# A change to a kernel

A Trainium2 kernel in Tile. Each change is traced through the code before it is run; then its result is given, and at the end why.

## The inputs

From the reference program:

~~~python
D_MODEL = 2048
BATCH = 1
SEQ = 256
DEPTH = 1
EPS = 1e-6
D_MIX = 2 * D_MODEL
CONV_WIDTH = 4
LRU_WIDTH = D_MIX // 2
LRU_HEADS = 16
LRU_HEAD_DIM = LRU_WIDTH // LRU_HEADS
LRU_C = 8.0
SSD_WIDTH = D_MIX - LRU_WIDTH
SSD_HEAD_DIM = 64
SSD_HEADS = SSD_WIDTH // SSD_HEAD_DIM
SSD_GROUPS = 4
HEADS_PER_GROUP = SSD_HEADS // SSD_GROUPS
SSD_STATE = 128
SSD_CHUNK = 128
SSD_GN = SSD_GROUPS * SSD_STATE
XBC_WIDTH = SSD_WIDTH + 2 * SSD_GN
O_LRU_GATE = 0
O_LRU_X = O_LRU_GATE + LRU_WIDTH
O_SSD_Z = O_LRU_X + LRU_WIDTH
O_SSD_XBC = O_SSD_Z + SSD_WIDTH
O_SSD_DT = O_SSD_XBC + XBC_WIDTH
IN_WIDTH = O_SSD_DT + SSD_HEADS
PEER_HEADS = 8
PEER_KEYS = 128
PEER_EXPERTS = PEER_KEYS * PEER_KEYS
PEER_TOPK = 16
PEER_QDIM = 256
PEER_HALF = PEER_QDIM // 2
PEER_BLOCK = 128
kernel_name = "hybrid_rglru_ssd_peer_adaln"
~~~

The reference program's inputs, by name, type and shape:

~~~text
x: float32 [1, 256, 2048]
c: float32 [1, 2048]
w_ada: float32 [1, 2048, 12288]
b_ada: float32 [1, 12288]
norm1_g: float32 [1, 2048]
w_in: float32 [1, 2048, 9248]
lru_conv_w: float32 [1, 4, 2048]
lru_conv_b: float32 [1, 2048]
lru_w_a: float32 [1, 16, 128, 128]
lru_b_a: float32 [1, 16, 128]
lru_w_i: float32 [1, 16, 128, 128]
lru_b_i: float32 [1, 16, 128]
lru_lambda: float32 [1, 2048]
ssd_conv_w: float32 [1, 4, 3072]
ssd_conv_b: float32 [1, 3072]
ssd_dt_bias: float32 [1, 32]
ssd_a_log: float32 [1, 32]
ssd_d: float32 [1, 32]
ssd_norm_g: float32 [1, 2048]
w_out: float32 [1, 4096, 2048]
norm2_g: float32 [1, 2048]
peer_w_q: float32 [1, 2048, 2048]
peer_sub_keys: float32 [1, 8, 2, 128, 128]
peer_u: float32 [1, 16384, 2048]
peer_v: float32 [1, 16384, 2048]
final_norm_g: float32 [2048]
~~~

## The kernel

This version passes the check below. Parts that the changes do not touch are left out, as marked.

~~~python
import math
from contextlib import ExitStack
import concourse.bass as bass
import concourse.tile as tile
from concourse import mybir
from concourse._compat import with_exitstack
# ... lines 7 to 12 stand in the diff
OP = mybir.AluOpType
AX = mybir.AxisListType
T = 256
D = 2048
# ... lines 17 to 26 stand in the diff
for _n, _w in (("c", 16), ("b_ada", 96), ("g1", 16), ("g2", 16), ("lcw", 64), ("lcb", 16),
               ("lba", 16), ("lbi", 16), ("lam", 16), ("scw", 96), ("scb", 24), ("dtb", 1),
               ("alog", 1), ("dsk", 16), ("sng", 16)):
    COLS[_n] = (_off, _w)
# ... lines 31 to 37 stand in the diff
    const = ctx.enter_context(tc.tile_pool(name="const", bufs=1))
    psum = ctx.enter_context(tc.tile_pool(name="psum", bufs=1, space=bass.MemoryType.PSUM))
    wp = ctx.enter_context(tc.tile_pool(name="wp", bufs=1))
    keep = ctx.enter_context(tc.tile_pool(name="keep", bufs=1))
    def bank(n):
        return psum.tile([128, 512], FT, name=f"b{n}")
    def bc(ap, *shape):
        return ap.to_broadcast(list(shape))
    cc = const.tile([128, NCOL], FT, name="cc")
    sp.dma_start(cc, cols)
    def col(name, i=0, n=1):
        o, w = COLS[name]
        return cc[:, o + i:o + i + n]
    ident = const.tile([128, 128], FT, name="ident")
    mask = const.tile([128, 128], FT, name="mask")
    ones = const.tile([128, 128], FT, name="ones")
    epsc = const.tile([128, 1], FT, name="epsc")
    dve.memset(ones, 1.0)
    dve.memset(epsc, EPS)
    pool.affine_select(ident, ones, pattern=[[-1, 128]], compare_op=OP.is_equal, fill=0.0,
                       base=0, channel_multiplier=1)
    pool.affine_select(mask, ones, pattern=[[1, 128]], compare_op=OP.is_ge, fill=0.0,
                       base=0, channel_multiplier=-1)
    items = []
# ... lines 62 to 64 left out
                      for b in range(4)), []) for h in range(2)]
    etiles = [e for e, h in half_in if h == 0]
    for e, h in half_in:
        items.append(w_in[e][:, h * 1024:(h + 1) * 1024])
    korder = list(range(16, 32)) + list(range(16))
    for h in range(2):
        for k in korder:
            items.append(w_out[k * 128:(k + 1) * 128, h * 1024:(h + 1) * 1024])
# ... lines 73 to 94 stand in the diff
        n = st["dma"]
        if n < len(items):
            raws[n] = wp.tile([128, 1024], FT, name="raw", bufs=NRAW)
            sp.dma_start(raws[n], items[n])
            st["dma"] += 1
    def issue_split():
        n = st["split"]
        if n < len(items):
            r = raws.pop(n)
            t = wp.tile([128, 2, 1024], FR, name="hl", bufs=NHL)
            act.activation(t[:, 0], r, AF.Copy)
            dve.tensor_sub(t[:, 1], r, t[:, 0].bitcast(FT))
            hls[n] = t
            st["split"] += 1
            issue_dma()
    def take():
        n = st["use"]
        st["use"] += 1
        return hls.pop(n)
    bg = []
    def bg_step(n=1):
        for _ in range(n):
            if bg:
                bg.pop(0)()
    def softplus(o, x, t):
        dve.scalar_tensor_tensor(t[0], x, -1.0, x, op0=OP.mult, op1=OP.max)
        act.activation(t[0], t[0], AF.Exp, scale=-1.0)
        dve.tensor_scalar(t[1], t[0], 2.0, None, op0=OP.add)
        dve.reciprocal(t[1], t[1])
        dve.tensor_mul(t[0], t[0], t[1])
        dve.tensor_mul(t[1], t[0], t[0])
        dve.tensor_scalar(t[2], t[1], 2.0 / 15, 2.0 / 13, op0=OP.mult, op1=OP.add)
        for d in (11, 9, 7, 5, 3, 1):
            dve.tensor_mul(t[2], t[2], t[1])
            dve.tensor_scalar(t[2], t[2], 2.0 / d, None, op0=OP.add)
        dve.tensor_mul(t[2], t[2], t[0])
        dve.scalar_tensor_tensor(o, x, 0.0, t[2], op0=OP.max, op1=OP.add)
    cact = const.tile([128, 16], FT, name="cact")
# ... lines 133 to 146 stand in the diff
    mod = const.tile([128, 6, 16], FT, name="mod")
    mixs = ExitStack()
    mix = mixs.enter_context(tc.tile_pool(name="mix", bufs=1))
    xx = mix.tile([128, 2, 16, 256], FT, name="xx", tag="Y1")
    for h in range(2):
        sp.dma_start(xx[:, 0, h * 8:(h + 1) * 8, :], xT[:, h * 8:(h + 1) * 8, :])
    p_ss = bank(6)
    for h in range(2):
        for q in range(2):
            s0 = 8 * h + 4 * q
            act.activation(xx[:, 1, s0:s0 + 4, :], xx[:, 0, s0:s0 + 4, :], AF.Square)
    for k in range(16):
        pe.matmul(p_ss[:, :256], ones, xx[:, 1, k, :], start=(k == 0), stop=(k == 15))
    rstd1 = mix.tile([128, 256], FT, name="rstd1", tag="rs")
    act.activation(rstd1, p_ss[:, :256], AF.Sqrt, scale=1.0 / D, bias=epsc)
    dve.reciprocal(rstd1, rstd1)
    for h in range(2):
# ... lines 164 to 205 stand in the diff
    def ada_step(n=1):
        for _ in range(n):
            u = ada["use"]
# ... lines 209 to 214 stand in the diff
            w = adr.pop(u)
            if k == 0:
                ada["acc"] = mix.tile([128, 1024], FT, name="adacc")
                dve.tensor_scalar(ada["acc"], w, cact[:, 0:1], None, op0=OP.mult)
            else:
                a = ada["acc"]
                dve.scalar_tensor_tensor(a, w, cact[:, k:k + 1], a, op0=OP.mult, op1=OP.add)
            ada["use"] += 1
            ada_dma()
            if k == 15:
                a = ada["acc"]
                def fin(a=a, s=s, h=h):
                    p = bank(7)
                    for i in range(8):
                        pe.matmul(p[:, i:i + 1], a[:, i * 128:(i + 1) * 128], ones[:, 0:1],
                                  start=True, stop=True)
                    dve.tensor_add(mod[:, s, 8 * h:8 * h + 8], p[:, :8], col("b_ada", 16 * s + 8 * h, 8))
                fin()
    y_ssd = None
    y_lru = {}
    L = [f"L{i}" for i in range(8)]
    def mm_in(ps):
        for h in range(2):
            w = take()
            for kk in range(8):
                k = 8 * h + kk
                wh = w[:, 0, kk * 128:(kk + 1) * 128]
                wl = w[:, 1, kk * 128:(kk + 1) * 128]
                pe.matmul(ps, wh, hT[:, k, 0, :], start=(k == 0), stop=False)
                pe.matmul(ps, wh, hT[:, k, 1, :], start=False, stop=False)
                pe.matmul(ps, wl, hT[:, k, 0, :], start=False, stop=(k == 15))
            issue_split()
    def conv(o, ps, wname, wi, bcol):
        w = [col(wname, wi * 4 + i) for i in range(4)]
        act.activation(o, ps, AF.Identity, scale=w[3], bias=bcol)
        for d in (1, 2, 3):
            dve.scalar_tensor_tensor(o[:, d:], ps[:, :T - d], w[3 - d], o[:, d:], op0=OP.mult, op1=OP.add)
    def split_to(hi, lo, src):
        act.activation(hi, src, AF.Copy)
        dve.tensor_sub(lo, src, hi.bitcast(FT))
    S = {}
    def dt_evac(ps):
# ... lines 257 to 270 left out
        def cols_step():
            p = bank(6)
            pv = p[:, :160].rearrange("p (a b) -> p a b", a=5)
            for i, src in enumerate((acsp[:32, :128], acsp[:32, 128:], o[:32, :128], o[:32, 128:],
                                     t2[:32, 2, :128])):
                pe.transpose(pv[:, i, :], src, ident[:32, :32])
            S["cols"] = mix.tile([128, 5, 32], FT, name="scols")
            act.activation(S["cols"], pv, AF.Copy)
        bg.append(cols_step)
    def ssd_steps(g):
        h0 = 8 * g
        xs, zs, B, C = S["xs"], S["zs"], S["B"], S["C"]
        M, CE, R = {}, {}, {}
        ctx_ = {}
        def r_pair(m):
            cl = S["cols"]
            b = bank(3 + m % 2)
            rv = b.rearrange("p (h c l) -> p h c l", h=2, c=2)
            for hh in range(2):
                h = h0 + 2 * m + hh
                pe.matmul(b[:, hh * 256:(hh + 1) * 256], bc(ident[:, h:h + 1], 128, 128), S["acs"],
                          start=True, stop=True)
            if m % 2 == 0:
                ctx_["D"] = mix.tile([128, 2, 512], FT, name="Dm", tag=L[3])
            d = ctx_["D"][:, m % 2].rearrange("p (h c l) -> p h c l", h=2, c=2)
            cb = cl[:, 0:2, h0 + 2 * m:h0 + 2 * m + 2].rearrange("p c h -> p h c")
# ... lines 297 to 306 stand in the diff
            for hh in range(2):
                q = slice(hh * 64, hh * 64 + 64)
                hc = slice((2 * m + hh) * 64, (2 * m + hh) * 64 + 64)
                pe.matmul(b[q, 0:128], ctx_["xdt"][:, 0, hc], M[m][:, hh, 0], start=True, stop=True)
                pe.matmul(b[q, 128:256], ctx_["xdt"][:, 1, hc], M[m][:, hh, 1], start=True, stop=False)
                pe.matmul(b[q, 128:256], ctx_["st"][:, hc], CE[m][:, hh], start=False, stop=True)
            if m == 0:
                ctx_["y"] = mix.tile([128, 4, 256], FT, name="yv", tag=L[0])
                ctx_["sq"] = mix.tile([128, 4, 256], FT, name="sqv", tag=L[1])
            y = ctx_["y"][:, m]
            dve.scalar_tensor_tensor(y, xs[m], col("dsk", 4 * g + m), b[:, :256], op0=OP.mult, op1=OP.add)
            pool.tensor_tensor(y, y, zs[m], op=OP.mult)
            act.activation(ctx_["sq"][:, m], y, AF.Square)
        def step_a():
            cl = S["cols"]
            xdt = mix.tile([128, 2, 512], FT, name="xdt", tag=L[2])
            xde_st = mix.tile([128, 2, 512], FT, name="xdest", tag=L[4])
            for c in range(2):
                b = bank(6 + c)
# ... lines 326 to 361 left out
        def step_h():
# ... lines 363 to 365 left out
            rs = mix.tile([128, 256], FT, name="rstd", tag="rs")
            act.activation(rs, b[:, :256], AF.Sqrt, scale=1.0 / 512, bias=epsc)
            dve.reciprocal(rs, rs)
            ctx_["rs"] = rs
        def step_i():
            for m in range(4):
                t = ctx_["sq"][:, m]
                dve.scalar_tensor_tensor(t, ctx_["y"][:, m], col("sng", 4 * g + m), ctx_["rs"],
                                         op0=OP.mult, op1=OP.mult)
                split_to(y_ssd[:, 4 * g + m, 0], y_ssd[:, 4 * g + m, 1], t)
        bg.extend([step_a, step_b, step_c, step_d, step_e, step_f, step_g, step_h, step_i])
    LR = {}
    def lru_gates(b, i):
        h = 4 * b + i
        xc = LR["xc"][:, i]
        def go():
            if i == 0:
                LR.update(a=keep.tile([128, 4, 256], FT, name="X0"),
                          m=keep.tile([128, 4, 256], FT, name="X1"),
                          gx=keep.tile([128, 4, 256], FT, name="X2"))
            w = LR["w"].pop(h)
# ... lines 387 to 423 stand in the diff
    LR["w"] = {}
    def lru_w_load():
        nonlocal nw
        if nw < 16:
            t = mix.tile([128, 2, 128], FT, name="wai", bufs=3)
            sp.dma_start(t, lru_w[nw])
            LR["w"][nw] = t
            nw += 1
    for slot, e in enumerate(etiles):
        p = bank(nmm % 3)
# ... lines 434 to 440 stand in the diff
        elif e >= 48:
            if 64 <= e < 68:
                S["B"] = o = mix.tile([128, 256], FT, name="Bt", tag=L[6])
            elif e >= 68:
                S["C"] = o = mix.tile([128, 256], FT, name="Ct", tag=L[7])
            else:
                i = (e - 48) % 4
                if i == 0:
                    t = mix.tile([128, 4, 256], FT, name="xst", tag="xs")
                    S["xs"] = [t[:, k] for k in range(4)]
                o = S["xs"][i]
            conv(o, ps, "scw", e - 48, col("scb", e - 48))
            act.activation(o, o, AF.Silu)
            if 48 <= e < 64 and (e - 48) % 4 == 3:
                t = mix.tile([128, 4, 256], FT, name="zst", tag="zs")
                S["zs"] = [t[:, k] for k in range(4)]
                ssd_steps((e - 48) // 4)
        elif e >= 32:
            act.activation(S["zs"][(e - 32) % 4], ps, AF.Silu)
        elif e >= 16:
            b, i = divmod(e - 16, 4)
            if e == 16:
                for _ in range(3):
                    lru_w_load()
            if i == 0:
                LR["xc"] = mix.tile([128, 4, 256], FT, name="xct", tag="xs")
            conv(LR["xc"][:, i], ps, "lcw", e - 16, col("lcb", e - 16))
            g = lru_gates(b, i)
            def go2(g=g):
                g()
# ... lines 471 to 484 stand in the diff
        x2[i] = keep.tile([128, 4, 256], FT, name=f"X{i}")
        sp.dma_start(x2[i], xT[:, 4 * i:4 * i + 4, :])
    ssq = None
    for h in range(2):
        ob = [bank(n) for n in ((0, 1, 2, 5) if h == 0 else (3, 4, 6, 7))]
        for n, k in enumerate(korder):
            w = take()
            y = y_ssd[:, k - 16] if k >= 16 else y_lru[k // 2][:, k % 2]
            for d in range(8):
                o = ob[d // 2][:, (d % 2) * 256:(d % 2) * 256 + 256]
                wh = w[:, 0, d * 128:(d + 1) * 128]
                wl = w[:, 1, d * 128:(d + 1) * 128]
                pe.matmul(o, wh, y[:, 0], start=(n == 0 and d % 2 == 0), stop=False, skip_group_check=True)
                pe.matmul(o, wh, y[:, 1], start=False, stop=False, skip_group_check=True)
# ... lines 499 to 509 stand in the diff
                    for i in range(4):
                        x_load(i)
        if h == 0:
            ssq = mix.tile([128, 256], FT, name="ssq", tag="acs")
        else:
            p_ss = bank(0)
            pe.matmul(p_ss[:, :256], ones, ssq, start=True, stop=False)
        for d in range(8):
            k = 8 * h + d
            o = ob[d // 2][:, (d % 2) * 256:(d % 2) * 256 + 256]
            xk = x2[k // 4][:, k % 4]
            dve.scalar_tensor_tensor(xk, o, mod[:, 2, k:k + 1], xk, op0=OP.mult, op1=OP.add)
            sq = mix.tile([128, 256], FT, name="sqo", tag="ri", bufs=2)
            act.activation(sq if (h or d) else ssq, xk, AF.Square)
            if h == 0:
                if d:
                    pool.tensor_tensor(ssq, ssq, sq, op=OP.add)
            else:
                pe.matmul(p_ss[:, :256], ones, sq, start=False, stop=(d == 7))
    rstd2 = mix.tile([128, 256], FT, name="rstd2", tag="rs")
    act.activation(rstd2, p_ss[:, :256], AF.Sqrt, scale=1.0 / D, bias=epsc)
    dve.reciprocal(rstd2, rstd2)
    dve.scalar_tensor_tensor(mod[:, 3], mod[:, 3], 1.0, col("g2", 0, 16), op0=OP.add, op1=OP.mult)
    h2 = keep.tile([128, 16, 2, 256], FR, name="H")
    for k in range(16):
        t = mix.tile([128, 256], FT, name="h2t", tag="ri", bufs=2)
        dve.scalar_tensor_tensor(t, x2[k // 4][:, k % 4], mod[:, 3, k:k + 1], rstd2, op0=OP.mult, op1=OP.mult)
        act.activation(h2[:, k, 0], t, AF.Identity, bias=mod[:, 4, k:k + 1])
        dve.scalar_tensor_tensor(h2[:, k, 1], t, mod[:, 4, k:k + 1], h2[:, k, 0].bitcast(FT),
                                 op0=OP.add, op1=OP.subtract)
    mixs.close()
    pr = ctx.enter_context(tc.tile_pool(name="pr", bufs=1))
    def mm_h2(ps):
        for h in range(2):
            w = take()
            for kk in range(8):
                k = 8 * h + kk
                wh = w[:, 0, kk * 128:(kk + 1) * 128]
                wl = w[:, 1, kk * 128:(kk + 1) * 128]
                pe.matmul(ps, wh, h2[:, k, 0], start=(k == 0), stop=False)
# ... lines 550 to 560 stand in the diff
        def go():
            for tb in range(2):
                b = bank(6 + tb)
                for i in range(4):
                    e = 4 * hq + i
                    pe.matmul(b[:, i * 128:(i + 1) * 128], qT[:, e, tb * 128:(tb + 1) * 128], kT[:, e, :],
                              start=True, stop=True)
                act.activation(sub[tb][:, 4 * hq:4 * hq + 4, :], b.rearrange("p (a b) -> p a b", a=4), AF.Copy)
        return go
    def acc_step(tb, q):
        def go():
            b = bank(tb * 2 + q % 2)
            for i in range(4):
                k = 4 * q + i
                pe.transpose(b[:, i * 128:(i + 1) * 128], x2[k // 4][:, k % 4, tb * 128:(tb + 1) * 128], ident)
            act.activation(acc[tb][:, q * 512:(q + 1) * 512], b, AF.Copy)
        return go
    for e in range(16):
        p = bank(4 + e % 2)
# ... lines 580 to 589 left out
    g2 = [keep.tile([128, 1024], FT, name=f"X{i}") for i in range(2)]
# ... lines 591 to 598 left out
    iota16 = const.tile([128, 128], F16, name="iota16")
    pool.iota(iota, pattern=[[1, 128]], base=0, channel_multiplier=0, allow_small_or_imprecise_dtypes=True)
    pool.iota(iota16, pattern=[[1, 128]], base=0, channel_multiplier=0, allow_small_or_imprecise_dtypes=True)
    iT = pr.tile([128, 256], F16, name="iT")
    jT = pr.tile([128, 256], F16, name="jT")
    gT = pr.tile([128, 2, 256], F16, name="gT")
    NEG = -3.0e38
    def topk_steps(tb):
# ... lines 607 to 617 left out
        def top1(e):
            def go():
                s = sub[tb][:, e, :]
                dve.max(v16[:, e, 0:8], s)
                dve.max_index(x16[:, e, 0:8], v16[:, e, 0:8], s)
                dve.match_replace(s, v16[:, e, 0:8], s, NEG)
                dve.max(v16[:, e, 8:16], s)
                dve.max_index(x16[:, e, 8:16], v16[:, e, 8:16], s)
# ... lines 626 to 631 left out
        def top2(h):
            def go():
                s = candf[:, h, :]
                dve.max(tv[:, h, 0:8], s)
                dve.max_index(tp[:, h, 0:8], tv[:, h, 0:8], s)
                dve.match_replace(s, tv[:, h, 0:8], s, NEG)
                dve.max(tv[:, h, 8:16], s)
                dve.max_index(tp[:, h, 8:16], tv[:, h, 8:16], s)
# ... lines 640 to 652 left out
        def decode(s):
            def go():
                oh = big[1].rearrange("p (h r k) -> p h r k", h=8, r=16)
                dve.tensor_tensor(oh, bc(kf[:, s, :, :, None], 128, 8, 16, 16),
                                  bc(iota[:, None, None, :16], 128, 8, 16, 16), op=OP.is_equal)
                src = xf.rearrange("p (h s) k -> p h s k", s=2)[:, :, s, None, :]
                pool.tensor_tensor(oh, oh, bc(src, 128, 8, 16, 16), op=OP.mult)
                dve.tensor_reduce(ij[:, s], oh, axis=AX.X, op=OP.add)
            return go
        def trans():
            p = bank(6 + tb)
            for i, src in enumerate((ij[:, 0], ij[:, 1], tv)):
                pe.transpose(p[:, i * 128:(i + 1) * 128], src.rearrange("p h k -> p (h k)"), ident)
            s = slice(tb * 128, (tb + 1) * 128)
            act.activation(iT[:, s], p[:, 0:128], AF.Copy)
            act.activation(jT[:, s], p[:, 128:256], AF.Copy)
            act.activation(gT[:, 0, s], p[:, 256:384], AF.Copy)
            dve.tensor_sub(gT[:, 1, s], p[:, 256:384], gT[:, 0, s])
        for e in range(16):
            steps.append(top1(e))
        steps.append(mkcand)
        for h in range(8):
# ... lines 675 to 713 stand in the diff
                w = Wt[b][:, :, n * NG:(n + 1) * NG].rearrange("p j t -> p t j")
# ... lines 715 to 777 stand in the diff
        act.activation(rf[:, tb:tb + 1], rf[:, tb:tb + 1], AF.Sqrt, scale=1.0 / D, bias=epsc)
        dve.reciprocal(rf[:, tb:tb + 1], rf[:, tb:tb + 1])
        dve.scalar_tensor_tensor(acc[tb], acc[tb], rf[:, tb:tb + 1], fg, op0=OP.mult, op1=OP.mult)
        sp.dma_start(out[tb * 128:(tb + 1) * 128, :], acc[tb])
def _layout(inp):
    import numpy as np
    def a(n):
        return np.asarray(inp[n])
    def colmaj(v):
        v = np.asarray(v)
        return v.reshape(-1, 128).T
    def pad128(v):
        o = np.zeros((128, 1), np.float32)
        o[:v.shape[0], 0] = v
        return o
    C = np.ascontiguousarray
    f = {}
    f["xT"] = C(a("x")[0].T.reshape(16, 128, T).transpose(1, 0, 2))
    b_ada = a("b_ada")[0].reshape(6, D)
    secs = (1, 0, 2, 4, 3, 5)
    conv = lambda w: w.T.reshape(-1, 128, 4).transpose(1, 0, 2).reshape(128, -1)
    parts = {
        "c": colmaj(a("c")[0]),
        "b_ada": np.concatenate([colmaj(b_ada[s]) for s in secs], 1),
        "g1": colmaj(a("norm1_g")[0]), "g2": colmaj(a("norm2_g")[0]),
        "lcw": conv(a("lru_conv_w")[0]), "lcb": colmaj(a("lru_conv_b")[0]),
        "lba": a("lru_b_a")[0].T, "lbi": a("lru_b_i")[0].T, "lam": colmaj(a("lru_lambda")[0]),
        "scw": conv(a("ssd_conv_w")[0]), "scb": colmaj(a("ssd_conv_b")[0]),
        "dtb": pad128(a("ssd_dt_bias")[0]), "alog": pad128(a("ssd_a_log")[0]),
        "dsk": colmaj(np.repeat(a("ssd_d")[0], 64)), "sng": colmaj(a("ssd_norm_g")[0]),
# ... lines 808 to 815 stand in the diff
    f["w_in"] = C(wi.reshape(16, 128, NE, 128).transpose(2, 1, 0, 3).reshape(NE, 128, D))
    f["lru_w"] = C(np.stack([a("lru_w_a")[0], a("lru_w_i")[0]], 2))
    f["w_out"] = a("w_out")[0]
    f["w_q"] = C(a("peer_w_q")[0].reshape(16, 128, 16, 128).transpose(2, 1, 0, 3).reshape(16, 128, D))
    f["keys"] = C(a("peer_sub_keys")[0].reshape(16, 128, 128).transpose(2, 0, 1))
    f["u_t"] = C(a("peer_u")[0].reshape(128, 128, 16, 128).transpose(1, 3, 2, 0).reshape(128, 128, D))
    f["v_t"] = C(a("peer_v")[0].reshape(128, 128, D).transpose(1, 0, 2))
    f["fng"] = a("final_norm_g")
    return {k: C(v) for k, v in f.items()}
def kernel(**inputs):
    import concourse.bacc as _bacc
    import concourse.tile as _tile
    from concourse import mybir as _mybir
    from concourse.bass_utils import run_bass_kernel_spmd as _run
    nc = _bacc.Bacc("TRN2", target_bir_lowering=False, num_devices=1)
    arrays = {f"in_{k}": v for k, v in _layout(inputs).items()}
    args = {k[3:]: nc.dram_tensor(k, v.shape, _mybir.dt.from_np(v.dtype), kind="ExternalInput").ap()
# ... lines 833 to 839 stand in the diff
    return r.results[0]["out_0"].reshape(1, T, D)
~~~

## The check

Each version is built for the chip and then run in the instruction-level simulator with its race detector on. The run must end, and the outputs must be finite and agree with the reference within bounds. A version can fail by a data race, a semaphore race, a deadlock, NaN or inf, wrong values, a read of memory that it has not written, or a refusal by the build. The simulator fills memory that was never written with NaN and refuses most reads of bytes that still belong to an earlier tile. Tile gives a tile its slot at its first write; tiles of one tag take their slots in the order in which the code first writes them, while other ready work may be reordered; a deadlock over slots is found when the kernel is built.

## Change 1, to the kernel above

~~~diff
--- before.py
+++ after.py
@@ -7,6 +7,7 @@
 FT = mybir.dt.float32
 FR = mybir.dt.float32r
 F16 = mybir.dt.float16
+F8 = mybir.dt.float8e4
 U32 = mybir.dt.uint32
 I32 = mybir.dt.int32
 AF = mybir.ActivationFunctionType
@@ -17,10 +18,10 @@
 KD = D // 128
 EPS = 1e-6
 NE = 73
-JB = 32
+JB = 16
 NB = 128 // JB
-NRAW = 5
-NHL = 5
+NRAW = 4
+NHL = 4
 GSCALE = 4096.0
 COLS = {}
 _off = 0
@@ -31,7 +32,7 @@
     _off += _w
 NCOL = _off
 @with_exitstack
-def hybrid_kernel(ctx, tc, xT, cols, w_ada_s, w_ada, w_in, lru_w, w_out, w_q, keys, u_t, v_t, fng, out):
+def hybrid_kernel(ctx, tc, xT, cols, w_ada, w_in, lru_w, w_out, w_q, keys, u_t, v_t, fng, out):
     nc = tc.nc
     pe, act, dve, pool, sp = nc.tensor, nc.scalar, nc.vector, nc.gpsimd, nc.sync
     ctx.enter_context(tc.manual_schedule())
@@ -73,22 +74,22 @@
     for e in range(16):
         for h in range(2):
             items.append(w_q[e][:, h * 1024:(h + 1) * 1024])
-    def add_u(js):
-        for j in js:
+    prog = [("U", j) for j in range(3 * JB)]
+    prog += [("V", 0, h, j) for h in range(2) for j in range(JB)]
+    for k in range(3, NB):
+        for i in range(JB):
+            prog.append(("U", k * JB + i))
+            for r in range(2):
+                h, j = divmod(2 * i + r, JB)
+                prog.append(("V", k - 2, h, j))
+    for b in (NB - 2, NB - 1):
+        prog += [("V", b, h, j) for h in range(2) for j in range(JB)]
+    for op in prog:
+        if op[0] == "U":
             for h in range(2):
-                items.append(u_t[j][:, h * 1024:(h + 1) * 1024])
-    def add_v(b, h):
-        for j in range(b * JB, (b + 1) * JB):
-            items.append(v_t[j][:, h * 1024:(h + 1) * 1024])
-    HB = JB // 2
-    add_u(range(JB))
-    for b in range(NB):
-        if b + 1 < NB:
-            add_u(range((b + 1) * JB, (b + 1) * JB + HB))
-        add_v(b, 0)
-        if b + 1 < NB:
-            add_u(range((b + 1) * JB + HB, (b + 2) * JB))
-        add_v(b, 1)
+                items.append(u_t[op[1]][:, h * 1024:(h + 1) * 1024])
+        else:
+            items.append(v_t[op[1] * JB + op[3]][:, op[2] * 1024:(op[2] + 1) * 1024])
     st = {"dma": 0, "split": 0, "use": 0}
     raws, hls = {}, {}
     def issue_dma():
@@ -133,14 +134,11 @@
     act.activation(cact, col("c", 0, 16), AF.Silu)
     lsp = const.tile([128, 16], FT, name="lsp")
     lspn = const.tile([128, 16], FT, name="lspn")
-    lnb = const.tile([128, 32], FT, name="lnb")
     tq = const.tile([128, 5, 16], FT, name="tq")
     dve.tensor_scalar(tq[:, 3], col("lam", 0, 16), -1.0, None, op0=OP.mult)
     softplus(tq[:, 4], tq[:, 3], [tq[:, i] for i in range(3)])
     dve.tensor_scalar(lsp, tq[:, 4], 8.0, None, op0=OP.mult)
     dve.tensor_scalar(lspn, tq[:, 4], -8.0, None, op0=OP.mult)
-    dve.tensor_scalar(lnb[:, :16], col("lba", 0, 16), -1.0, None, op0=OP.mult)
-    dve.tensor_scalar(lnb[:, 16:], col("lbi", 0, 16), -1.0, None, op0=OP.mult)
     nega = const.tile([128, 1], FT, name="nega")
     act.activation(nega, col("alog"), AF.Exp)
     dve.tensor_scalar(nega, nega, -1.0, None, op0=OP.mult)
@@ -164,42 +162,54 @@
         dve.tensor_mul(xx[:, 1, 8 * h:8 * h + 8, :], xx[:, 0, 8 * h:8 * h + 8, :],
                        bc(rstd1[:, None, :], 128, 8, 256))
     hT = keep.tile([128, 16, 2, 256], FR, name="H")
-    p_ad = bank(7)
     ar = {}
     n_a = 32
     def ada_load(n):
-        k, s = divmod(n, 2)
-        ar[n] = wp.tile([128, 16, 128], FT, name="hl", bufs=NHL)
-        sp.dma_start(ar[n].rearrange("p a b -> p (a b)"), w_ada_s[s][k])
+        q, r = divmod(n, 8)
+        sec, c4 = divmod(r, 4)
+        ar[n] = wp.tile([128, 4, 512], FT, name="hl", bufs=NHL)
+        o = (1 - sec) * D + q * 512
+        sp.dma_start(ar[n], w_ada[c4 * 512:(c4 + 1) * 512, o:o + 512].rearrange("(k p) d -> p k d", p=128))
     for n in range(NHL):
         ada_load(n)
     for n in range(n_a):
-        k, s = divmod(n, 2)
+        q, r = divmod(n, 8)
+        sec, c4 = divmod(r, 4)
         w = ar.pop(n)
-        for kc in range(16):
-            pe.matmul(p_ad[:, n:n + 1], w[:, kc, :], cact[:, kc:kc + 1], start=(kc == 0), stop=(kc == 15))
+        if c4 == 0:
+            aa = mix.tile([128, 512], FT, name="aa", bufs=2, tag="ri")
+            dve.tensor_scalar(aa, w[:, 0], cact[:, 0:1], None, op0=OP.mult)
+        for i in range(4):
+            if c4 or i:
+                dve.scalar_tensor_tensor(aa, w[:, i], cact[:, 4 * c4 + i:4 * c4 + i + 1], aa,
+                                         op0=OP.mult, op1=OP.add)
         if n + NHL < n_a:
             ada_load(n + NHL)
         else:
             issue_dma()
-        dve.tensor_add(mod[:, s, k:k + 1], p_ad[:, n:n + 1], col("b_ada", 16 * s + k))
-        if s == 1:
-            dve.scalar_tensor_tensor(mod[:, 0, k:k + 1], mod[:, 0, k:k + 1], 1.0, col("g1", k),
-                                     op0=OP.add, op1=OP.mult)
-            dve.tensor_scalar(xx[:, 0, k, :], xx[:, 1, k, :], mod[:, 0, k:k + 1], mod[:, 1, k:k + 1],
-                              op0=OP.mult, op1=OP.add)
-            act.activation(hT[:, k, 0, :], xx[:, 0, k, :], AF.Copy)
-            dve.tensor_sub(hT[:, k, 1, :], xx[:, 0, k, :], hT[:, k, 0, :].bitcast(FT))
+        if c4 == 3:
+            p = bank(7)
+            for i in range(4):
+                pe.matmul(p[:, i:i + 1], aa[:, i * 128:(i + 1) * 128], ones[:, 0:1], start=True, stop=True)
+            dve.tensor_add(mod[:, sec, 4 * q:4 * q + 4], p[:, :4], col("b_ada", 16 * sec + 4 * q, 4))
+        if r == 7:
+            dve.scalar_tensor_tensor(mod[:, 0, 4 * q:4 * q + 4], mod[:, 0, 4 * q:4 * q + 4], 1.0,
+                                     col("g1", 4 * q, 4), op0=OP.add, op1=OP.mult)
+            for k in range(4 * q, 4 * q + 4):
+                dve.tensor_scalar(xx[:, 0, k, :], xx[:, 1, k, :], mod[:, 0, k:k + 1], mod[:, 1, k:k + 1],
+                                  op0=OP.mult, op1=OP.add)
+                act.activation(hT[:, k, 0, :], xx[:, 0, k, :], AF.Copy)
+                dve.tensor_sub(hT[:, k, 1, :], xx[:, 0, k, :], hT[:, k, 0, :].bitcast(FT))
     for _ in range(NHL):
         issue_split()
-    adq = [(s, h, k) for s in (3, 4, 2, 5) for h in range(2) for k in range(16)]
+    adq = [(s, h, k) for s in (2, 3, 4, 5) for h in range(2) for k in range(16)]
     ada = {"dma": 0, "use": 0, "acc": None}
     adr = {}
     def ada_dma():
         n = ada["dma"]
         if n < len(adq):
             s, h, k = adq[n]
-            adr[n] = mix.tile([128, 1024], FT, name="adr", bufs=2)
+            adr[n] = mix.tile([128, 1024], FT, name="adr", bufs=3)
             o = {2: 2, 3: 4, 4: 3, 5: 5}[s] * D + h * 1024
             sp.dma_start(adr[n], w_ada[k * 128:(k + 1) * 128, o:o + 1024])
             ada["dma"] += 1
@@ -209,6 +219,7 @@
             if u >= len(adq):
                 return
             if u == 0:
+                ada_dma()
                 ada_dma()
                 ada_dma()
             s, h, k = adq[u]
@@ -297,10 +308,10 @@
             dve.tensor_tensor(d, rv, bc(cb[:, :, :, None], 128, 2, 2, 128), op=OP.subtract)
             ee = mix.tile([128, 2, 128], FT, name="Ee", bufs=2, tag="ri")
             act.activation(ee, rv[:, :, 1, :], AF.Exp)
-            dve.tensor_scalar(d, d, 0.0, None, op0=OP.min)
             act.activation(d, d, AF.Exp)
             pool.tensor_tensor(ee, ee, bc(C[:, None, 128:], 128, 2, 128), op=OP.mult)
-            dve.tensor_tensor(d, d, bc(ctx_["cbm"][:, None], 128, 2, 2, 128), op=OP.mult)
+            for hh in range(2):
+                dve.scalar_tensor_tensor(d[:, hh], d[:, hh], 1.0, ctx_["cbm"], op0=OP.min, op1=OP.mult)
             M[m], CE[m] = d, ee
         def y_pair(m):
             b = bank(5 + 2 * (m % 2))
@@ -387,37 +398,35 @@
             p = bank(3 + i % 2)
             for s in range(2):
                 pe.matmul(p[:, s * 256:(s + 1) * 256], w[:, s], xc, start=True, stop=True)
-            ri = mix.tile([128, 2, 256], FT, name="ri", bufs=2)
-            for s in range(2):
-                act.activation(ri[:, s], p[:, s * 256:(s + 1) * 256], AF.Exp, scale=-1.0,
-                               bias=lnb[:, 16 * s + h:16 * s + h + 1])
-            dve.tensor_scalar(ri, ri, 1.0, None, op0=OP.add)
-            dve.reciprocal(ri, ri)
-            act.activation(LR["a"][:, i], ri[:, 0], AF.Exp, scale=lspn[:, h:h + 1])
-            th = LR["m"][:, i]
-            act.activation(th, ri[:, 0], AF.Tanh, scale=lsp[:, h:h + 1])
-            pool.tensor_tensor(LR["gx"][:, i], ri[:, 1], xc, op=OP.mult)
-            dn = ri[:, 0]
-            dve.tensor_scalar(dn, th, 1.0, None, op0=OP.add)
-            dve.reciprocal(dn, dn)
-            dve.scalar_tensor_tensor(th, th, 2.0, dn, op0=OP.mult, op1=OP.mult)
+            r, gx = LR["a"][:, i], LR["gx"][:, i]
+            act.activation(r, p[:, :256], AF.Sigmoid, bias=col("lba", h))
+            act.activation(gx, p[:, 256:], AF.Sigmoid, bias=col("lbi", h))
+            act.activation(LR["m"][:, i], r, AF.Tanh, scale=lsp[:, h:h + 1])
+            pool.tensor_tensor(gx, gx, xc, op=OP.mult)
         return go
-    def lru_scan():
-        LR["h"] = keep.tile([128, 4, 256], FT, name="X3")
-        act.activation(LR["m"], LR["m"], AF.Sqrt)
-        pool.tensor_tensor(LR["gx"], LR["gx"], LR["m"], op=OP.mult)
-        for i in range(4):
-            dve.tensor_tensor_scan(LR["h"][:, i], LR["a"][:, i], LR["gx"][:, i], 0.0,
-                                   op0=OP.mult, op1=OP.add)
-    def lru_out(b, i):
-        t = LR["gg"][:, i]
+    def lru_scan(b):
         def go():
-            h = 4 * b + i
-            if h % 2 == 0:
-                y_lru[h // 2] = mix.tile([128, 2, 2, 256], FR, name="ylru", tag=L[h // 2])
-            y = y_lru[h // 2][:, h % 2]
-            pool.tensor_tensor(t, t, LR["h"][:, i], op=OP.mult)
-            split_to(y[:, 0], y[:, 1], t)
+            LR["h"] = hh = keep.tile([128, 4, 256], FT, name="X3")
+            a, m, gx = LR["a"], LR["m"], LR["gx"]
+            for i in range(4):
+                act.activation(a[:, i], a[:, i], AF.Exp, scale=lspn[:, 4 * b + i:4 * b + i + 1])
+            act.activation(hh, a, AF.Square)
+            dve.scalar_tensor_tensor(m, hh, 1.0, m, op0=OP.add, op1=OP.mult)
+            act.activation(m, m, AF.Sqrt)
+            pool.tensor_tensor(gx, gx, m, op=OP.mult)
+            for i in range(4):
+                dve.tensor_tensor_scan(hh[:, i], a[:, i], gx[:, i], 0.0, op0=OP.mult, op1=OP.add)
+        return go
+    def lru_out(b):
+        t, hh = LR["gg"], LR["h"]
+        def go():
+            act.activation(t, t, AF.Gelu_apprx_tanh)
+            for q in range(2):
+                n = 2 * b + q
+                y_lru[n] = y = mix.tile([128, 2, 2, 256], FR, name="ylru", tag=L[n])
+                u = t[:, 2 * q:2 * q + 2]
+                pool.tensor_tensor(u, u, hh[:, 2 * q:2 * q + 2], op=OP.mult)
+                split_to(y[:, :, 0], y[:, :, 1], u)
         return go
     nmm = 0
     nw = 0
@@ -434,7 +443,7 @@
         nmm += 1
         ps = p[:, :256]
         mm_in(ps)
-        bg_step(2 if e in (47, 16, 21, 25, 29) else 1)
+        bg_step(2 if e in (47, 16) else 1)
         if e == 72:
             y_ssd = mix.tile([128, 16, 2, 256], FR, name="yssd", tag="Y1")
             dt_evac(ps)
@@ -471,14 +480,15 @@
                 lru_w_load()
             bg.append(go2)
             if i == 3:
-                bg.append(lru_scan)
+                bg.append(lru_scan(b))
         else:
             b, i = divmod(e, 4)
             if i == 0:
                 LR["gg"] = mix.tile([128, 4, 256], FT, name="ggt", tag="zs")
-            act.activation(LR["gg"][:, i], ps, AF.Gelu_apprx_tanh)
-            bg.append(lru_out(b, i))
-        if slot >= 20:
+            act.activation(LR["gg"][:, i], ps, AF.Copy)
+            if i == 3:
+                bg.append(lru_out(b))
+        if e < 32:
             ada_step(1)
     x2 = {}
     def x_load(i):
@@ -499,11 +509,8 @@
                 pe.matmul(o, wl, y[:, 0], start=False, stop=(n == 31), skip_group_check=True)
             issue_split()
             bg_step()
+            ada_step(2)
             if h == 0:
-                ada_step(2)
-                if n == 12:
-                    while ada["use"] < len(adq):
-                        ada_step()
                 if n == 14:
                     while bg:
                         bg_step()
@@ -550,11 +557,10 @@
                 pe.matmul(ps, wh, h2[:, k, 1], start=False, stop=False)
                 pe.matmul(ps, wl, h2[:, k, 0], start=False, stop=(k == 15))
             issue_split()
-    qk = pr.tile([128, 8192], FT, name="qk", tag="W0")
-    qT = qk[:, :4096].rearrange("p (e t) -> p e t", e=16)
-    kT = qk[:, 4096:6144].rearrange("p (e t) -> p e t", e=16)
+    qT = pr.tile([128, 16, 256], FT, name="qT", tag="W2")
+    kT = pr.tile([128, 16, 128], FT, name="kT", tag="W1")
     sp.dma_start(kT, keys)
-    tk = pr.tile([128, 8192], FT, name="tk", tag="W1")
+    tk = pr.tile([128, 8192], FT, name="tk", tag="A8")
     sub = [tk[:, i * 2048:(i + 1) * 2048].rearrange("p (a b) -> p a b", a=16) for i in range(2)]
     acc = [pr.tile([128, D], FT, name=f"acc{t}") for t in range(2)]
     def sub_step(hq):
@@ -675,39 +681,44 @@
             steps.append(top2(h))
         steps += [soft, decode(0), decode(1), trans]
         return steps
-    Wt = {}
-    NG = 8
+    Wt, Wl, ob = {}, {}, {}
+    NG = 16
+    oh = {}
     def u_slot(j):
         b, jj = divmod(j, JB)
         if jj == 0:
-            Wt[b] = pr.tile([128, JB, 256], FT, name="Wt", tag=f"W{b % 2}")
+            Wt[b] = pr.tile([128, JB, 256], FT, name="Wt", tag=f"W{b % 3}")
         p = bank(4 + j % 2)
         mm_h2(p[:, :256])
         act.activation(Wt[b][:, jj, :], p[:, :256], AF.Gelu_apprx_tanh)
+    def a_step(n):
+        def go():
+            if n == 0:
+                oh["a"] = pr.tile([128, T, 128], F8, name="a8", tag="A8")
+            s = slice(n * 16, (n + 1) * 16)
+            dve.tensor_tensor(oh["a"][:, s], bc(iota16[:, None, :], 128, 16, 128),
+                              bc(iT[:, s, None], 128, 16, 128), op=OP.is_equal, saturate=False)
+        return go
     def g_steps(b):
         pend = {}
         def onehot(n):
-            t0 = n * NG
-            a = pr.tile([128, NG, 128], F16, name="oh", bufs=2)
+            s = slice(n * NG, (n + 1) * NG)
             o = pr.tile([128, NG, 2, JB], F16, name="ohb", bufs=2)
-            dve.tensor_tensor(a, bc(iota16[:, None, :], 128, NG, 128),
-                               bc(iT[:, t0:t0 + NG, None], 128, NG, 128), op=OP.is_equal)
             dve.tensor_tensor(o[:, :, 1, :], bc(iota16[:, None, b * JB:(b + 1) * JB], 128, NG, JB),
-                               bc(jT[:, t0:t0 + NG, None], 128, NG, JB), op=OP.is_equal)
-            pool.tensor_tensor(o[:, :, 0, :], o[:, :, 1, :], bc(gT[:, 0, t0:t0 + NG, None], 128, NG, JB), op=OP.mult)
-            pool.tensor_tensor(o[:, :, 1, :], o[:, :, 1, :], bc(gT[:, 1, t0:t0 + NG, None], 128, NG, JB), op=OP.mult)
-            pend[n] = (a, o)
+                              bc(jT[:, s, None], 128, NG, JB), op=OP.is_equal)
+            pool.tensor_tensor(o[:, :, 0, :], o[:, :, 1, :], bc(gT[:, 0, s, None], 128, NG, JB), op=OP.mult)
+            pool.tensor_tensor(o[:, :, 1, :], o[:, :, 1, :], bc(gT[:, 1, s, None], 128, NG, JB), op=OP.mult)
+            pend[n] = o
         def step(n):
             def go():
                 if n == 0:
                     onehot(0)
-                a, o = pend.pop(n)
+                o = pend.pop(n)
                 if n + 1 < T // NG:
                     onehot(n + 1)
-                p = bank(6 + n % 2)
-                pv = p.rearrange("p (t s j) -> p t s j", t=NG, s=2)
+                pv = bank(6 + n % 2).rearrange("p (t s j) -> p t s j", t=NG, s=2)
                 for t in range(NG):
-                    pe.matmul(pv[:, t], a[:, t], o[:, t], start=True, stop=True)
+                    pe.matmul(pv[:, t], oh["a"][:, n * NG + t], o[:, t], start=True, stop=True)
                 gl = pr.tile([128, NG, JB], FT, name="gl", bufs=2)
                 act.activation(gl, pv[:, :, 1], AF.Copy)
                 dve.tensor_tensor(gl, pv[:, :, 0], gl, op=OP.add)
@@ -715,63 +726,65 @@
                 dve.scalar_tensor_tensor(w, gl, 1.0 / GSCALE, w, op0=OP.mult, op1=OP.mult)
             return go
         return [step(n) for n in range(T // NG)]
-    def v_pass(b, h, nbg=0):
-        ob = [bank(n) for n in range(4)]
-        wl = {}
+    def v_slot(b, h, jj):
         def wsplit(q):
             t = keep.tile([128, 2, 2, 256], FR, name=f"X{2 + q % 2}")
             split_to(t[:, 0], t[:, 1], Wt[b][:, 2 * q:2 * q + 2, :])
-            wl[q] = t
-        wsplit(0)
-        for jj in range(JB):
-            q, r = divmod(jj, 2)
-            if r == 0 and q + 1 < JB // 2:
-                wsplit(q + 1)
-            w = wl[q] if r == 0 else wl.pop(q)
-            v = take()
-            for tb in range(2):
-                s = slice(tb * 128, (tb + 1) * 128)
-                for c in range(2):
-                    o = ob[tb * 2 + c]
-                    vs = slice(c * 512, (c + 1) * 512)
-                    pe.matmul(o, w[:, 0, r, s], v[:, 0, vs], start=(jj == 0), stop=False)
-                    pe.matmul(o, w[:, 0, r, s], v[:, 1, vs], start=False, stop=False)
-                for c in range(2):
-                    vs = slice(c * 512, (c + 1) * 512)
-                    pe.matmul(ob[tb * 2 + c], w[:, 1, r, s], v[:, 0, vs], start=False, stop=(jj == JB - 1))
-            issue_split()
-            bg_step(nbg)
+            Wl[q] = t
+        if jj == 0:
+            for n in range(4):
+                ob[n] = bank(n)
+            wsplit(0)
+        q, r = divmod(jj, 2)
+        if r == 0 and q + 1 < JB // 2:
+            wsplit(q + 1)
+        w = Wl[q] if r == 0 else Wl.pop(q)
+        v = take()
         for tb in range(2):
+            s = slice(tb * 128, (tb + 1) * 128)
             for c in range(2):
                 o = ob[tb * 2 + c]
-                s = slice(h * 1024 + c * 512, h * 1024 + (c + 1) * 512)
-                t = pr.tile([128, 512], FT, name="vt", tag="oh", bufs=2)
-                dve.tensor_tensor(t, o, g2[h][:, c * 512:(c + 1) * 512], op=OP.mult)
-                pool.tensor_tensor(acc[tb][:, s], acc[tb][:, s], t, op=OP.add)
-    t0s, t1s = topk_steps(0), topk_steps(1)
-    bg.extend(t0s + t1s)
-    for j in range(JB):
-        u_slot(j)
-        bg_step(2)
-    while bg:
-        bg_step()
-    bg.extend(g_steps(0))
-    for b in range(NB):
-        if b + 1 < NB:
-            for j in range((b + 1) * JB, (b + 1) * JB + HB):
-                u_slot(j)
-                bg_step(2)
-            while bg:
+                vs = slice(c * 512, (c + 1) * 512)
+                pe.matmul(o, w[:, 0, r, s], v[:, 0, vs], start=(jj == 0), stop=False)
+                pe.matmul(o, w[:, 0, r, s], v[:, 1, vs], start=False, stop=False)
+            for c in range(2):
+                vs = slice(c * 512, (c + 1) * 512)
+                pe.matmul(ob[tb * 2 + c], w[:, 1, r, s], v[:, 0, vs], start=False, stop=(jj == JB - 1))
+        issue_split()
+        if jj == JB - 1:
+            for tb in range(2):
+                for c in range(2):
+                    o = ob.pop(tb * 2 + c)
+                    s = slice(h * 1024 + c * 512, h * 1024 + (c + 1) * 512)
+                    t = pr.tile([128, 512], FT, name="vt")
+                    dve.tensor_tensor(t, o, g2[h][:, c * 512:(c + 1) * 512], op=OP.mult)
+                    pool.tensor_tensor(acc[tb][:, s], acc[tb][:, s], t, op=OP.add)
+    bg.extend(topk_steps(0) + topk_steps(1) + [a_step(n) for n in range(16)])
+    gdone = 0
+    for n, op in enumerate(prog):
+        if op[0] == "U":
+            u_slot(op[1])
+            if op[1] < 3 * JB:
+                bg_step(2 if op[1] < 2 * JB else 3)
+                if op[1] == 2 * JB - 1:
+                    bg.extend(g_steps(0))
+                if op[1] == 3 * JB - 1:
+                    while bg:
+                        bg_step()
+                    bg.extend(g_steps(1) + g_steps(2))
+            else:
+                if op[1] % JB == 0 and op[1] // JB > 3:
+                    bg.extend(g_steps(op[1] // JB - 1))
                 bg_step()
-        v_pass(b, 0)
-        if b + 1 < NB:
-            for j in range((b + 1) * JB + HB, (b + 2) * JB):
-                u_slot(j)
-            bg.extend(g_steps(b + 1))
-        v_pass(b, 1, nbg=1)
-    fg = pr.tile([128, D], FT, name="fg", tag="W0")
+        else:
+            v_slot(*op[1:])
+            if op[1] == 0 or op[1] == NB - 2:
+                if op[1] == NB - 2 and op[2] == 0 and op[3] == 0:
+                    bg.extend(g_steps(NB - 1))
+                bg_step()
+    fg = pr.tile([128, D], FT, name="fg", tag="A8")
     sp.dma_start(fg, bass.AP(tensor=fng.tensor, offset=fng.offset, ap=[[0, 128], [1, D]]))
-    sqf = pr.tile([128, D], FT, name="sqf", tag="W1")
+    sqf = pr.tile([128, D], FT, name="sqf", tag="W0")
     rf = const.tile([128, 2], FT, name="rf")
     for tb in range(2):
         act.activation(sqf, acc[tb], AF.Square, accum_out=rf[:, tb:tb + 1])
@@ -808,8 +821,6 @@
     }
     f["cols"] = C(np.concatenate([parts[n] for n in COLS], 1))
     wa = a("w_ada")[0]
-    f["w_ada_s"] = C(np.stack([wa[:, s * D:(s + 1) * D].reshape(16, 128, 16, 128).transpose(2, 1, 0, 3)
-                               .reshape(16, 128, D) for s in (1, 0)]))
     f["w_ada"] = wa
     wi = np.zeros((D, NE * 128), np.float32)
     wi[:, :a("w_in").shape[2]] = a("w_in")[0]
@@ -833,7 +844,7 @@
             for k, v in arrays.items()}
     o = nc.dram_tensor("out_0", (T, D), FT, kind="ExternalOutput").ap()
     with _tile.TileContext(nc) as tc:
-        hybrid_kernel(tc, args["xT"], args["cols"], args["w_ada_s"], args["w_ada"], args["w_in"],
+        hybrid_kernel(tc, args["xT"], args["cols"], args["w_ada"], args["w_in"],
                       args["lru_w"], args["w_out"], args["w_q"], args["keys"], args["u_t"], args["v_t"],
                       args["fng"], o)
     r = _run(nc, [arrays], core_ids=[0])
~~~

### Trace

1. Hunks in order.
- F8 is added. JB goes 32→16 (NB = 8), NRAW and NHL go 5→4.
- The `w_ada_s` argument is dropped.
- `prog` replaces `add_u`/`add_v` as the order of `items`.
- `lnb` is removed.
- Early ada: `hl` tiles [128,4,512], accumulator `aa` (tag `ri`), then `bank(7)`.
- `adq` order becomes 2,3,4,5, with `adr` bufs 2→3.
- `r_pair`: the min is fused with the mask multiply.
- LRU: Sigmoid gates, factories `lru_scan(b)` and `lru_out(b)`, tiles X0..X3, `ggt`, L0..L7.
- `bg_step` counts change; `ada_step(1)` runs for `e < 32`.
- Output projection: `ada_step(2)` moves out of `if h == 0`, and the catch-up at `n == 12` goes.
- `qT` takes tag W2, `kT` W1, `tk` A8.
- Peer: `a8` in F8, NG = 16, `Wt` tags W0..W2, `v_slot`, a new driver loop, `fg` on A8, `sqf` on W0.
- Host layout and call lose `w_ada_s`.

2. `items` against `take()`. A U op appends two halves and `mm_h2` takes two. A V op appends one and `v_slot` takes one. For k = 3, i = 15, r = 1, `divmod(31, 16)` gives h = 1, j = 15, so each block's 32 V slots are covered. The same list drives both sides, so the streams agree.

3. Early ada. `divmod(n, 8)` gives q = 0..3; r//4 is the section and c4 the group of four row blocks. The offset `(1 - sec) * D` gives section 1 for sec 0, matching host `secs = (1, 0, ...)`. Sixteen row blocks enter `aa`: the first by `tensor_scalar`, the other fifteen by the fused add. Each column then gets its partition sum by `ones[:, 0:1]`. An `hl` tile holds 4·512·4 = 8192 bytes, as [2,1024] does. `aa` is 2048 bytes, the size of the old `ri`. At most four `hl` tiles are live: a load follows the last read of the tile it replaces. Closed.

4. LRU algebra. With z = lsp·r, `m` = tanh z and a = e^-z. Then (a²+1)·tanh z = 1 − a², which equals the old 2th/(1+th). `hh` holds a² and is overwritten by the scan only after `m` has used it. Closed.

5. Does `lru_out(b)` capture `LR["h"]` before the scan has set it? The tile order lies in lines left out. If each SSD group is B, C, four x, four z, then nine steps stand queued after e = 63; tiles 44..47 pop five and e = 16 pops two, leaving h and i. Tiles 17, 18, 19 pop h, i and the first gate. Tiles 0, 1, 2 pop three gates, and e = 3 pops the scan before `bg.append(lru_out(b))`. On that order the capture is good. For block 1, `out0` is popped at e = 20, before the new `ggt` at e = 4 and the next X3. No fault is shown by the printed lines.

6. `r_pair`. `scalar_tensor_tensor(d[:, hh], d[:, hh], 1.0, ctx_["cbm"], op0=OP.min, op1=OP.mult)` relies on exp(min(x,0)) = min(exp(x),1). Inf from a large upper-triangle difference would be clamped to 1 before the multiply. A and dt sizes would decide whether an inf on the way counts; the printed lines do not settle that.

7. `ada_step` counts. `adq` has 4·2·16 = 128 entries. With `e < 32`, exactly 32 tiles call `ada_step(1)`, so u = 0..31 are done, all of section 2. In the projection `ada_step(2)` runs for every n. Half 0 has n = 0..31, so 64 steps cover u = 32..95, sections 3 and 4. Half 1 starts at u = 96 and consumes section 5, u = 96..127, over n = 0..15. Values would be ready in time: `mod[:, 2]` is read after half 0, and 3 and 4 after half 1.

8. Which bank does the finish of an accumulation use? At `if k == 15:` `fin()` runs `p = bank(7)` and eight matmuls. The k = 15 steps are u = 15, 31, 47, 63, 79, 95, 111, 127. Those up to u = 95 fall in the tile loop or in half 0, whose output banks are `(0, 1, 2, 5)`; bank 7 is free of the projection there. u = 111 is the second step of n = 7 in half 1 (96 + 14 + 1), and u = 127 the second of n = 15.

9. Half 1 has `ob = [bank(n) for n in (... (3, 4, 6, 7))]`, so `ob[3]` is a tile of tag `b7`. It is first written at n = 0, d = 6, by `start=(n == 0 and d % 2 == 0)`. It is written again by every n up to 31, and read by `dve.scalar_tensor_tensor(xk, o, ...)` for d = 6, 7 only after the n loop. The PSUM pool has `bufs=1`, so `b7` has one slot.

10. At n = 7 the first matmul of `fin` writes the new `b7` tile and needs that slot. Its release waits for all accessors of `ob[3]`: the matmuls of n = 8..31 and the DVE reads after them. Could those go first? `tc.manual_schedule()` appears to keep code order, and the Trainium skill states that MATMULs start and complete in program order, so queue order does not get around it. Under a free order the chain still closes: `ada["acc"]` is a one-slot `adacc`, u = 112 needs the release of the u = 111 accumulator that `fin` reads, and in-order DVE work of later steps stands before the evacuation of `ob[3]`. The second `fin` at n = 15 repeats the demand. The former guard, `while ada["use"] < len(adq)` at n = 12 of half 0, finished all of it before bank 7 was taken, and it is gone. The slot wait has no way out.

11. Peer schedule, briefly. The queue holds 2·29 + 16 = 74 steps; 32 slots pop 64, then g(0) adds 16, and 16 slots at three each clear 26. V of block 0 pops g(1) and g(2). g(3) is queued at U 64 and done by U 79, before V(3) in k = 5. `Wt[3]` on W0 is first written after V(0) has ended. g(7) runs inside V(6). Banks are 4 and 5 for U, 6 and 7 for g, 0..3 for V. No clash.

12. `a8` is 256·128 = 32768 bytes, as `tk` is, and is written after both top-k lists. PSUM use is 16·2·16 = 512 columns. The matmul mixes an F8 stationary with an F16 moving operand; the Trainium skill does not say whether that pair is legal. Space in this phase: W and A8 +16 KiB, raw and hl −12 KiB, `oh`/`vt` −2 KiB, about +2 KiB net. The full total cannot be formed, since the top-k tiles are left out.

13. Weighing. The `b7` demand at u = 111 is certain on every schedule and is found when the slots are laid out. The F8 operand, the space total and the unclamped exp are only possible faults. The forecast is a build that stops on a slot deadlock between `fin` and `ob[3]` in half 1 of the output projection.

Verdict before the run: it deadlocks (chance of passing: 5 in 100).

### Result

The version deadlocked.

~~~text
DeadlockException: Deadlock detected!
Tile hl_7475 (needed by I-7476, InstActivation from kernel.py::106) is waiting for a slot of tag 'hl' (without tag= or offset=, a tile's tag is its name) of pool 'wp' (bufs=4); all of that tag's slots are held by hl_7325, hl_7360, hl_7395, hl_7430.
Tile b7_7441 (needed by I-7442, InstMatmult from kernel.py::240) is waiting for a slot of tag 'b7' (without tag= or offset=, a tile's tag is its name) of pool 'psum' (bufs=1); all of that tag's slots are held by b7_7159.
Tile raw_7478 (needed by I-7479, InstDMACopy from kernel.py::99) is waiting for a slot of tag 'raw' (without tag= or offset=, a tile's tag is its name) of pool 'wp' (bufs=4); all of that tag's slots are held by raw_7328, raw_7363, raw_7398, raw_7433.
If the tiles on a line above must be live at the same time, raise bufs= for their tag or give some of them another tag.
  line 846, in kernel: with _tile.TileContext(nc) as tc:
~~~

## Trying a fix

Steps 8 to 10 found it. The second line of the message is theirs: b7_7441, the tile of `fin` at u = 111, waits for b7_7159, which is `ob[3]` of half 1. The waits of hl_7475 and raw_7478 come from n = 8, behind that stop.

~~~diff
--- before.py
+++ after.py
@@ -236,5 +236,5 @@
                 a = ada["acc"]
                 def fin(a=a, s=s, h=h):
-                    p = bank(7)
+                    p = bank(5 if s == 5 else 7)
                     for i in range(8):
                         pe.matmul(p[:, i:i + 1], a[:, i * 128:(i + 1) * 128], ones[:, 0:1],
~~~

Section 5 is u = 96..127, all in half 1, whose outputs hold banks 3, 4, 6 and 7. Bank 5 is then free once half 0 has been evacuated, and `p_ss` takes bank 0. Sections 2 to 4 keep bank 7, before half 1 takes it. The patch adds no tile size. Faults hidden so far may show: the F8 with F16 matmul, or wrong values. A pass is likelier than not. Chance of passing: 78 in 100.

The patched version produced NaN or inf.

~~~text
NonfiniteError: dt.float32@Dm_1105_set:[[1024, 128], [1, 512]]_acted has 23353 nonfinite elements, 35.63385009765625%
~~~

### A second try, on top of the first

The first fault is gone: the build ended and the run started. Another that it hid now shows, the one that step 6 left open. The message names the activation output `Dm`, [128, 512], with 23353 of 65536 elements nonfinite, or 35.6 percent. `Dm` is `d` in `r_pair`: `rv` minus `cb`, then `act.activation(d, d, AF.Exp)`. In the half where l is below the partition the difference of the running sums is positive, and exp overflows fp32 near 88.7. The strict half is 4 x 8128 = 32512 elements, so the count fits there. Change 1 dropped `dve.tensor_scalar(d, d, 0.0, None, op0=OP.min)`; its `min` with 1.0 comes only after the inf has been written. A repair has to bound the exponent before exp, so that line returns; the fused multiply stays.

~~~diff
--- before.py
+++ after.py
@@ -309,4 +309,5 @@
             ee = mix.tile([128, 2, 128], FT, name="Ee", bufs=2, tag="ri")
             act.activation(ee, rv[:, :, 1, :], AF.Exp)
+            dve.tensor_scalar(d, d, 0.0, None, op0=OP.min)
             act.activation(d, d, AF.Exp)
             pool.tensor_tensor(ee, ee, bc(C[:, None, 128:], 128, 2, 128), op=OP.mult)
~~~

The exponent is at most 0, so exp stays within 0 and 1, and the later `min` with 1.0 changes nothing there. The line works in place on `d`, so no tile or slot is added, and Tile orders it between the subtraction and exp. The other printed exp inputs of the change, in `lru_scan`, are negative. The run stopped early, so the LRU, the F8 one-hot and the V passes are still untested; they carry the remaining risk. Chance of passing: 77 in 100.

The patched version passed the check.

The pass confirms both patches together; the clamp was not tried without the bank change, and neither version was run on a chip. Both cure their faults and leave the rest of the change in place. The clamp brings back the vector instruction that the change had dropped and leaves the later `min` with 1.0 redundant. By the code, that `min` would have turned inf into 1 anyway, so the clamp removes the inf that the check refuses and changes no value that later lines use. The sign claim in the second cause rests partly on left-out `dt_evac` lines.

## Why change 1 failed

The deciding rule comes from the code and the first message: one tag with one slot cannot hold two live tiles. Before the change, the catch-up at `n == 12` finished all ada work in half 0, while bank 7 was free.

The second rule comes from the second message: the check refuses an inf that an activation writes, even where a later `min` would remove it. The old `min` with 0.0 before exp had protected that line.

On a chip. The build stops while the instructions are being ordered, so no program exists and nothing reaches a chip.

The trace in hindsight. The forecast of a deadlock was right, and steps 8 to 10 decided it. One claim in step 10 is not supported: that the chain closes even under a free order. It relies on vector work staying in code order, which a free order does not give, so step 13's "certain on every schedule" is too strong.

Step 6 raised the inf but left it open, and step 13 counted it as only a possible fault; the second run showed it. Step 6's "upper-triangle difference" names the wrong side of `d` as it lies in the tile: `mask` keeps l at or above the partition, and the positive differences lie on the other side, below the diagonal. Step 5 rested on the left-out tile order, and step 10 guessed at what `manual_schedule()` does. Step 12's F8 with F16 operands and its tile sizes are untouched in the patched version, so the pass settles them for the build and the simulator.

To carry over. When background work is moved into a loop that holds PSUM accumulators across all its trips, find the trip on which it asks for each bank and compare that bank with the accumulators live on that trip. When a clamp is moved behind a function that can overflow, ask whether the value in between may be inf.
